# A change to a kernel

A Trainium2 kernel in raw Bass. Each change is traced through the code before it is run; then its result is given, and at the end why.

## The inputs

From the reference program:

~~~python
D_MODEL = 1024
BATCH = 1
SEQ = 512
DEPTH = 2
DEC_BATCH = 1
DEC_SEQ = 64
PAST_LEN = 512
CHUNK = 64
Q_BLOCK = 128
EPS = 1e-6
F32 = jnp.float32
RW_HEADS = 8
RW_HEAD_DIM = 64
RW_WIDTH = RW_HEADS * RW_HEAD_DIM
RW_DECAY_LORA = 64
RW_ICLR_LORA = 64
RW_GATE_LORA = 128
RW_SPLITS = (RW_WIDTH, RW_WIDTH, RW_WIDTH, RW_DECAY_LORA, RW_ICLR_LORA, RW_GATE_LORA)
RW_COLS = sum(RW_SPLITS)
RW_GN_EPS = 64e-5
SA_HEADS = 8
SA_KV_HEADS = 2
SA_HEAD_DIM = 64
SA_WIDTH = SA_HEADS * SA_HEAD_DIM
IDX_HEADS = 4
IDX_DIM = 64
TOPK_MAX = 256
ROPE_THETA = 500000.0
ROPE_DIM = SA_HEAD_DIM // 4
INDEX_SCALE = (IDX_DIM ** -0.5) * (IDX_HEADS ** -0.5)
SA_SPLITS = (SA_WIDTH, SA_KV_HEADS * SA_HEAD_DIM, SA_KV_HEADS * SA_HEAD_DIM, IDX_HEADS * IDX_DIM, IDX_DIM, IDX_HEADS)
SA_COLS = sum(SA_SPLITS)
RET_HEADS = 4
RET_HEAD_DIM = 128
RET_WIDTH = RET_HEADS * RET_HEAD_DIM
RET_ROPE_BASE = 10000.0
RET_COLS = 4 * RET_WIDTH
N_BRANCH = 3
GATE_COLS = N_BRANCH * D_MODEL
def setup_inputs(seed: int = 0) -> dict:
    key = jax.random.key(seed)
    ks = iter(jax.random.split(key, 32))
    nrm = lambda shape, scale: jax.random.normal(next(ks), shape, F32) * scale
    D = D_MODEL
    return {
        'x_prompt': nrm((BATCH, SEQ, D), 1.0),
        'x_sample': nrm((DEC_BATCH, DEC_SEQ, D), 1.0),
        'cache_dsa_k': nrm((DEPTH, DEC_BATCH, PAST_LEN, SA_KV_HEADS, SA_HEAD_DIM), 1.0),
        'cache_dsa_v': nrm((DEPTH, DEC_BATCH, PAST_LEN, SA_KV_HEADS, SA_HEAD_DIM), 1.0),
        'cache_dsa_ik': nrm((DEPTH, DEC_BATCH, PAST_LEN, IDX_DIM), 1.0),
        'state_rwkv': nrm((DEPTH, DEC_BATCH, RW_HEADS, RW_HEAD_DIM, RW_HEAD_DIM), 1.0),
        'state_rwkv_shift': nrm((DEPTH, DEC_BATCH, RW_COLS), 1.0),
        'state_ret': nrm((DEPTH, DEC_BATCH, RET_HEADS, RET_HEAD_DIM, RET_HEAD_DIM), 1.0),
        'norm1_g': 1.0 + nrm((DEPTH, D), 0.05),
        'w_in': nrm((DEPTH, D, IN_COLS), D ** -0.5),
        'rwkv_mu': jax.random.uniform(next(ks), (DEPTH, RW_COLS), F32),
        'rwkv_w0': nrm((DEPTH, RW_WIDTH), 0.5),
        'rwkv_w2': nrm((DEPTH, RW_DECAY_LORA, RW_WIDTH), 0.5 * RW_DECAY_LORA ** -0.5),
        'rwkv_a0': nrm((DEPTH, RW_WIDTH), 0.1),
        'rwkv_a2': nrm((DEPTH, RW_ICLR_LORA, RW_WIDTH), 0.5 * RW_ICLR_LORA ** -0.5),
        'rwkv_g2': nrm((DEPTH, RW_GATE_LORA, RW_WIDTH), RW_GATE_LORA ** -0.5),
        'rwkv_k_k': 0.85 + nrm((DEPTH, RW_WIDTH), 0.1),
        'rwkv_k_a': 1.0 + nrm((DEPTH, RW_WIDTH), 0.1),
        'rwkv_r_k': nrm((DEPTH, RW_HEADS, RW_HEAD_DIM), 0.1),
        'rwkv_lnx_g': 1.0 + nrm((DEPTH, RW_WIDTH), 0.05),
        'w_br_rwkv': nrm((DEPTH, RW_WIDTH, D), RW_WIDTH ** -0.5),
        'w_br_dsa': nrm((DEPTH, SA_WIDTH, D), SA_WIDTH ** -0.5),
        'w_br_ret': nrm((DEPTH, RET_WIDTH, D), RET_WIDTH ** -0.5),
        'w_o': nrm((DEPTH, D, D), D ** -0.5),
        'norm2_g': 1.0 + nrm((DEPTH, D), 0.05),
        'w_up': nrm((DEPTH, D, D_FF), D ** -0.5),
        'w_down': nrm((DEPTH, D_FF, D), D_FF ** -0.5),
        'final_norm_g': 1.0 + nrm((D,), 0.05),
    }
def setup_inputs(seed=0):
    import zlib
    import numpy as np
    out = dict(_drawn_inputs(seed))
    spreads = {}
    factors = {'rwkv_lnx_g': 2.915}
    for name, (base, spread) in spreads.items():
        noise = np.random.default_rng([zlib.crc32(name.encode()), seed]).standard_normal(out[name].shape)
        drawn = base * np.exp(spread * noise) if base else spread * noise
        out[name] = __import__('jax').numpy.asarray(drawn.astype(out[name].dtype))
    for name, factor in factors.items():
        out[name] = (out[name] * factor).astype(out[name].dtype)
    return out
~~~

## The kernel

This version passes the check below. Parts that the changes do not touch are left out, as marked.

~~~python
from contextlib import ExitStack
import numpy as np
import concourse.bass as bass
from concourse import mybir
F32 = mybir.dt.float32
F32R = mybir.dt.float32r
ALU = mybir.AluOpType
ACT = mybir.ActivationFunctionType
EXP_LN = "natural_log_exp_and_others"
P = 128
DEPTH = 2
D = 1024
KT = D // P
TP, TS = 512, 64
T = TP + TS
HALF = T // 2
TX = T + 1
SX = TP + 1
C = 64
# ... lines 20 to 23 left out
SA_SCALE = 64 ** -0.5
IDX_SCALE = (64 ** -0.5) * (4 ** -0.5)
RET_SCALE = 128 ** -0.5
NEG = -1e30
FILL, MARK, EDGE = -3.0e38, -3.4e38, -3.2e38
TOPK_P = min(256, TP // 4)
TOPK_S = min(256, (TP + TS) // 4)
FF = 4
N_RET, N_SA, N_RW, N_GATE = 16, 9, 14, 24
T_RET = 0
T_SA = T_RET + N_RET
T_RW = T_SA + N_SA
T_GATE = T_RW + N_RW
T_SPARE = T_GATE + N_GATE
T_BR = T_SPARE + 1
# ... lines 39 to 41 left out
RAW, SPLIT = 4, 2
assert NT % RAW == 0 and NT % SPLIT == 0
U_BR = T_BR
U_WO = U_BR + 24
# ... lines 46 to 66 stand in the diff
    return at * total // sum(shares), (at + BODY_SHARE[body]) * total // sum(shares)
def done(first, end):
    return range(first // KT, end // KT)
PARAMS = {}
for _name, _n in (("g1", 8), ("g2", 8), ("mu", 14), ("w0", 4), ("a0", 4), ("k_k", 4), ("k_a", 4),
                  ("r_k", 4), ("lnx", 4), ("shift", 14)):
    PARAMS[_name] = (sum(v[1] for v in PARAMS.values()), _n)
# ... lines 74 to 80 left out
        self.sem, self.runs, self.names = sem, runs, list(names)
    def at(self, name, layer, run=0):
# ... lines 83 to 85 left out
def free_before(u, layer, back=0):
    same = [w for w in range(NU) if w != T_SPARE and buffer_of(w) == buffer_of(u)]
    return layer * len(same) + (sum(1 for w in same if w < u) + START + back)
def used_after(t, layer, half=0):
# ... lines 90 to 92 left out
def build(nc, dr, outs):
    with ExitStack() as ctx:
        def sb(name, shape, dt=F32):
            return ctx.enter_context(nc.sbuf_tensor(name, shape, dt))
        def sem(name):
            return ctx.enter_context(nc.semaphore(name))
# ... lines 99 to 105 left out
        ysa = y_mix[:, 0:4, :]
        yret = y_mix[:, 4:8, :]
        cst = sb("cst", [P, 5 * P])
        ident, ones, blk, rot_sa, rot_ret = (cst[:, P * i:P * i + P] for i in range(5))
# ... lines 110 to 114 left out
        WORDS_B = 21184
        with nc.sbuf_tensor("region_b", [P, WORDS_B], F32) as region_b:
# ... lines 117 to 152 left out
        shift_out = cw(28)
        gate_dsa = ra[:, 2 * T:4 * T].rearrange("p (a b) -> p a b", b=T)
        cs = Carve()
        cs.at = cw.at
        qi = ra[:, 0:2 * T].rearrange("p (a b) -> p a b", b=T)
        kd = cs(2, T + TP)
        ki = cs(T + TP)
        v_new, v_old = cs(5, P), cs(4, P)
        wi = cs(5, 4)
        k_rope, v_ch = cs(T), cs(T)
# ... lines 163 to 175 stand in the diff
        lora_g = cw(512)
# ... lines 177 to 179 left out
        sq_t, clamped = pt[:, :, 0:TX], cw(4, TX)
        z_at = WORDS_B - 512
        assert cw.at <= z_at
        cw.at = w_at
# ... lines 184 to 189 left out
        cw.at = z_at
# ... lines 191 to 193 left out
        cp = Carve()
        cp.at = w_at
# ... lines 196 to 201 left out
        dense = [ctx.enter_context(nc.psum_tensor(f"dense{i}", [P, 1024], F32)) for i in range(2)]
        mix = [ctx.enter_context(nc.psum_tensor(f"mix{i}", [P, 1024], F32)) for i in range(2)]
# ... lines 204 to 215 stand in the diff
        gate_ready, out_stored = sem("gate_ready"), sem("out_stored")
        w_loaded = [sem(f"w_loaded{i}") for i in range(RAW)]
        w_high, w_split, w_used = sem("w_high"), sem("w_split"), sem("w_used")
        dense_free = [sem("dense_free0"), sem("dense_free1")]
        sq_ready, ssq_ready, rs_ready, act_ready = sem("sq_ready"), sem("ssq_ready"), sem("rs_ready"), sem("act_ready")
        normed, high_ready = sem("normed"), sem("high_ready")
        rope_raw, rope_rot, rope_done = sem("rope_raw"), sem("rope_rot"), sem("rope_done")
        ret_sig = sem("ret_sig")
        ret_pe = Steps(sem("ret_pe"), R5, ["turned", "gram", "state"])
        ret_dve = Steps(sem("ret_dve"), R5, ["staged", "k_tm", "scores"])
        ret_act = Steps(sem("ret_act"), R5, ["v_tm", "out"])
# ... lines 227 to 233 stand in the diff
        at_turned_sb, at_out = sem("at_turned_sb"), sem("at_out")
        shift_act, shift_dve = sem("shift_act"), sem("shift_dve")
# ... lines 236 to 240 left out
        rw_pe = Steps(sem("rw_pe"), R5, ["gram", "turned"]
                      + [f"{k}_{n}_{h}" for n in range(last + 1) for k in ("m1", "x") for h in (0, 1)])
        rw_act = Steps(sem("rw_act"), R5, ["lt", "v_tm", "turned"] + [f"m1_{n}_{h}" for n, h in lev])
# ... lines 244 to 306 left out
        def _(pe):
            def acc(out, lhsT, rhs, start, stop):
                return nc.tensor.matmul(out, lhsT, rhs, start=start, stop=stop, skip_group_check=True)
            def wide(out, lhsT, rhs, width, start=True, stop=True):
                acc(out[:, 0:512], lhsT, rhs[:, 0:512], start, stop)
                return acc(out[:, 512:width], lhsT, rhs[:, 512:width], start, stop)
# ... lines 313 to 321 left out
            def dense_tile(slot, buffer, split_count, free_count, hi, lo, k0=0, ks=KT, half=0, fresh=None, used=2):
# ... lines 323 to 325 left out
                for k in range(ks):
                    if fresh:
                        fresh(k)
                    mm = dense_slice(buf, slot, hi, lo, half * ks + k, k0 + k, k == 0, k == ks - 1)
# ... lines 330 to 333 left out
            def fill(l, t0, slices):
                for s in range(*slices):
                    t, k = t0 + s // KT, s % KT
                    buffer = buffer_of(t)
                    if k == 0:
                        pe.wait_ge(w_split, l * NT + (t + 1))
                        pe.wait_ge(dense_free[buffer], free_before(t, l))
                    mm = dense_slice(dense[buffer], t % SPLIT, act_hi, act_lo, k, k, k == 0, k == KT - 1)
                    if k == KT - 1:
                        mm.then_inc(w_used, 4 if t == T_SPARE - 1 else 2)
            def sum_squares(n):
                for k in range(KT):
                    pe.wait_ge(sq_ready, n * KT + k + 1)
# ... lines 347 to 355 stand in the diff
                first = 4 * i
                def early(n):
                    nonlocal first
                    if i < 4:
                        fill(l, T_SA, (first, first + n))
                        first += n
# ... lines 362 to 365 left out
                for h in range(4):
                    mm = nc.tensor.transpose(bank[1][0:n, h * P:(h + 1) * P], v_st[:, h, 0:n], ident)
                mm.then_inc(ret_pe.sem, 1)
                for h in range(4):
                    mm = acc(bank[2][0:n, h * P:h * P + n], k_st[:, h, 0:n], q_st[:, h, 0:n], True, True)
# ... lines 371 to 381 left out
                pe.wait_ge(ret_dve.sem, ret_dve.at("scores", l, i))
# ... lines 383 to 429 left out
                                pe.wait_ge(rw_act.sem, rw_act.at("turned", l, f))
# ... lines 431 to 534 left out
            def passed():
                pe.sem_inc(waited_pe, 1)
            pe.wait_ge(in_const, 48)
            sum_squares(0)
            with pe.Fori(0, DEPTH) as l:
                for t in range(N_RET):
                    fresh = (lambda k: pe.wait_ge(act_ready, l * (2 * KT) + k + 1)) if t == 0 else None
                    tile(l, T_RET + t, T_RET + t, act_hi, act_lo, fresh=fresh)
                    if 1 <= t <= 8:
                        rotate(l, t - 1, rot_ret, t_raw)
# ... lines 545 to 547 left out
                pe.wait_ge(ret_state, l * C9 + C9)
# ... lines 549 to 630 stand in the diff
                        pe.wait_ge(lora_dve.sem, lora_dve.at(f"clamp{j - 2}", l))
                    wide(dense[j % 2], blk, sq_t[:, j % 2, :], TX).then_inc(lora_pe.sem, 1)
                pe.wait_ge(in_rw, l * 48 + 48)
                for j in range(4):
                    w_ps, a_ps = (mix, dense)[j % 2]
# ... lines 636 to 688 left out
        def _(act):
            def op(out, in_, func, **kw):
                return nc.scalar.activation(out, in_, func, **kw)
# ... lines 692 to 716 left out
                act.wait_ge(ret_pe.sem, ret_pe.at("turned", l, i))
# ... lines 718 to 735 left out
                    act.wait_ge(rw_pe.sem, rw_pe.at("turned", l, f - 1))
# ... lines 737 to 749 left out
                        act.wait_ge(rw_pe.sem, rw_pe.at("turned", l, f))
# ... lines 751 to 824 left out
            with act.Fori(0, DEPTH) as l:
# ... lines 826 to 833 left out
                for t in range(N_RET):
                    if t < 8 and t >= 2:
                        act.wait_ge(rope_done, l * 16 + (t - 1))
                    buf = taken(l, T_RET + t, T_RET + t)
                    free = dense_free[t % 2]
                    if t < 8:
                        op(halves(t_raw[:, t % 2, :]), buf, ACT.Copy, scale=1.0 if t < 4 else RET_SCALE).then_inc(rope_raw, 1)
                        act.wait_ge(rope_raw, l * 16 + (t + 1))
                        act.sem_inc(free, 1)
                    elif t < 12:
# ... lines 844 to 849 stand in the diff
                act.dma_start(layer_of(outs["st_ret_p"], l).rearrange("p (h e) -> p h e", e=P), st0[:, :, :]).then_inc(out_stored, 16)
# ... lines 851 to 859 left out
                def post_rs(h):
# ... lines 861 to 863 left out
                    root(t_cos[:, h % 2, :], mix[h % 2], T, 1.0 / P, 0).then_inc(post_act.sem, 1)
                for name in post_act.names:
# ... lines 866 to 872 stand in the diff
                                      layer_of(dr["k_old"], l)[kv * C:kv * C + C, :]).then_inc(in_sa, 16)
# ... lines 874 to 883 stand in the diff
                    if n is not None:
                        op(halves(s_raw[:, n % 2, :]), buf, ACT.Copy).then_inc(rope_raw, 1)
                        act.wait_ge(rope_raw, l * 16 + (n + 1))
                    else:
                        op(halves(v_ch), buf, ACT.Copy).then_inc(sa_v, 1)
# ... lines 889 to 900 stand in the diff
                        if f >= N_RW:
                            gates_away(l, T_RW, [f], gate_dsa)
                            continue
                        u = T_RW + f
                        buf = taken(l, u, u)
                        if f >= 2:
                            act.wait_ge(shift_dve, l * N_RW + (f - 1))
# ... lines 908 to 952 stand in the diff
                act.wait_ge(out_stored, l * OUTS + 80)
                act.dma_start(lora_wa, layer_of(dr["lora_wa"], l)).then_inc(in_rw, 16)
# ... lines 955 to 961 stand in the diff
                        act.wait_ge(lora_dve.sem, lora_dve.at(f"kk0_{j}", l))
# ... lines 963 to 1039 left out
        def _(dve):
            v = nc.vector
            def settle():
                v.drain()
            def passed():
                dve.sem_inc(waited_dve, 1)
# ... lines 1046 to 1059 left out
            def rope(l, n, raw, tc, tr, cos, sin, dst, rows=P):
                s = slice(0, rows)
# ... lines 1062 to 1068 stand in the diff
                ch = l * C9 + 2 * i
# ... lines 1070 to 1075 left out
                dve.wait_ge(ret_pe.sem, ret_pe.at("turned", l, i))
# ... lines 1077 to 1120 left out
                        dve.wait_ge(rw_pe.sem, rw_pe.at("turned", l, f))
# ... lines 1122 to 1166 left out
            with dve.Fori(0, DEPTH) as l:
# ... lines 1168 to 1173 left out
                for h in range(4):
                    u = 12 + h
                    dve.wait_ge(ret_sig, l * 4 + (h + 1))
                    v.tensor_tensor(halves(rg[:, h, :]), out_of(dense[u % 2]), halves(rg[:, h, :]), ALU.mult).then_inc(dense_free[u % 2], 1)
                settle()
                with dve.Fori(0, 4) as i:
                    retention_step(l, i, P, st0, st1, st0)
                retention_step(l, 4, C, st_s, st1, None)
                for h in range(4):
                    dve.wait_ge(post_act.sem, post_act.at(f"rs{h}", l))
                    v.tensor_tensor(t_rot[:, h % 2, :], yret[:, h, :], t_cos[:, h % 2, :], ALU.mult)
# ... lines 1185 to 1204 stand in the diff
                def token_shift(tiles):
                    for t in tiles:
                        if t >= N_RW:
                            continue
# ... lines 1209 to 1262 stand in the diff
                        v.reciprocal(stat[0:n, half, 3:4], stat[0:n, half, 2:3])
                        settle()
# ... lines 1265 to 1273 stand in the diff
                    dve.wait_ge(gate_stored[p], l * (16 * N_GATE // 2) + 16 * GATES_DSA // 2)
# ... lines 1275 to 1279 left out
                for j in range(4):
                    dve.wait_ge(lora_pe.sem, lora_pe.at(f"ssq{j}", l))
                    v.tensor_scalar(clamped[:, j, :], dense[j % 2][:, 0:TX], 1e-24, None, ALU.max).then_inc(lora_dve.sem, 1)
# ... lines 1283 to 1391 left out
    half = len(freqs)
    cos, sin = np.ones((rows, T), np.float32), np.zeros((rows, T), np.float32)
    for h in range(0, rows, width):
        for part in (0, half):
# ... lines 1396 to 1430 left out
def weight_tiles(w):
    n = w.shape[1] // P
    return w.reshape(KT, P, n, P).transpose(2, 1, 0, 3).reshape(n, P, KT * P)
def kernel(**inputs):
# ... lines 1435 to 1441 left out
    stream = []
    for l in range(DEPTH):
# ... lines 1444 to 1450 stand in the diff
        for c in range(FF):
            stream.append(weight_tiles(a["w_up"][l][:, c * D:(c + 1) * D]))
            stream.append(weight_tiles(a["w_down"][l][c * D:(c + 1) * D, :]))
    arrays["stream"] = np.ascontiguousarray(np.concatenate(stream, 0))
# ... lines 1455 to 1467 left out
    dr = {k: nc.dram_tensor(f"in_{k}", v.shape, mybir.dt.from_np(v.dtype), kind="ExternalInput").ap()
# ... lines 1469 to 1477 left out
    kv = lambda n, s: o[n][:, :, s].transpose(0, 2, 1).reshape(DEPTH, 1, -1, 2, C)
    ik = lambda s: o["ik_new"][:, :, s].transpose(0, 2, 1)[:, None]
    rw = lambda n: o[n].reshape(DEPTH, 2, C, 4, C).transpose(0, 3, 1, 4, 2).reshape(DEPTH, 1, 8, C, C)
    ret = lambda n: o[n].reshape(DEPTH, P, 4, P).transpose(0, 2, 1, 3)[:, None]
    shift = lambda i: o["shift"][:, :, 14 * i:14 * i + 14].transpose(0, 2, 1).reshape(DEPTH, 1, 1792)
    pr, sa = slice(0, TP), slice(TP, T)
# ... lines 1484 to 1486 left out
~~~

## The check

Each version is built for the chip and then run in the instruction-level simulator with its race detector on. The run must end, and the outputs must be finite and agree with the reference within bounds. A version can fail by a data race, a semaphore race, a deadlock, NaN or inf, wrong values, a read of memory that it has not written, or a refusal by the build. The simulator fills memory that was never written with NaN and refuses most reads of bytes that still belong to an earlier tile.

## Change 1, to the kernel above

~~~diff
--- before.py
+++ after.py
@@ -46,21 +46,30 @@
 U_MLP = U_WO + KT
 NU = U_MLP + FF * 2 * KT
 assert NU % 2 == 0
+SA_ROTARY = {1: 8, 2: 9, 3: 10, 5: 11, 6: 12, 7: 13, 8: 14}
+SA_STEP = {0: 8, 1: 9, 2: 10, 4: 11, 5: 12, 6: 13, 7: 14, 8: 15}
+SA_ORDER = (6, 7, 8, 5, 4, 0, 1, 2, 3)
 GATES_DSA = 6
-FILL_TOPK = (0, 18, 20, 20, 22)
-FILL_HEAD = (1, 1)
 T_GATE_RW = T_GATE + GATES_DSA
-assert GATES_DSA % 2 == 0 and sum(FILL_TOPK) + 5 * 8 * sum(FILL_HEAD) == (N_RW + GATES_DSA) * KT
+FILL_STEP = ((3, 2), (3, 3), (3, 2), (2, 2), (0, 0))
+assert GATES_DSA % 2 == 0 and sum(map(sum, FILL_STEP)) * 8 == (N_RW + GATES_DSA) * KT
+IX_KEYS = (0, 256, 384, 512, 576)
+IX_PIECES = ((), ((0, 256),), ((0, 384),), ((0, 512),), ((0, 288), (288, 576)))
+IX_HEADS = [(b, i) for b in range(1, 5) for i in range(4)]
+N_PIECES = sum(len(IX_PIECES[b]) for b, i in IX_HEADS)
+ROUNDS = (0, TOPK_P // 8, TOPK_P // 8, TOPK_P // 8, TOPK_S // 8)
+STEP_ROUNDS = {}
+for _b, _steps in ((2, range(0, 8)), (3, range(8, 16)), (4, range(16, 32))):
+    for _i, _s in enumerate(_steps):
+        STEP_ROUNDS[_s] = (_b, ROUNDS[_b] * _i // len(_steps), ROUNDS[_b] * (_i + 1) // len(_steps))
+SA_ROUNDS = {12: (0, 4), 13: (4, 8), 14: (8, 12), 15: (12, 16)}
 STEP_CHUNKS = (2, 2, 2, 2, 1)
 RW_BODIES = ((0, None), (1, 0), (2, 1), (3, 2), (4, 3), (None, 4))
 BODY_STAGES = (12, 18, 18, 18, 18, 3)
 BODY_SHARE = (3, 2, 2, 2, 2, 2)
-def fill_range(b, h=None, part=0):
-    first = sum(FILL_TOPK[:b]) + b * 8 * sum(FILL_HEAD)
-    if h is None:
-        return first, first + FILL_TOPK[b]
-    first += FILL_TOPK[b] + h * sum(FILL_HEAD) + (FILL_HEAD[0] if part else 0)
-    return first, first + FILL_HEAD[part]
+def fill_range(b, h, part):
+    first = 8 * sum(map(sum, FILL_STEP[:b])) + h * sum(FILL_STEP[b]) + (FILL_STEP[b][0] if part else 0)
+    return first, first + FILL_STEP[b][part]
 def body_range(body, stage):
     total, shares = (N_GATE - GATES_DSA) * KT, [n * w for n, w in zip(BODY_STAGES, BODY_SHARE)]
     at = sum(shares[:body]) + stage * BODY_SHARE[body]
@@ -163,13 +172,17 @@
         top8 = cs(8)
         prob_t = cs(2, 512)
         stat = cs(2, 4)
+        xw = x[:, :, :].rearrange("p a b -> p (a b)")
+        ix_score = [None] + [xw[:, sum(IX_KEYS[:b]):sum(IX_KEYS[:b + 1])] for b in range(1, 5)]
+        x_at = sum(IX_KEYS)
+        relu_sb = xw[:, x_at:x_at + 2 * T].rearrange("p (a b) -> p a b", b=T)
+        bias0 = xw[:, x_at + 2 * T:x_at + 2 * T + P]
+        s_tab = xw[:, x_at + 2 * T + P:x_at + 4 * T + P]
+        s_cos, s_sin = s_tab[:, 0:T], s_tab[:, T:2 * T]
+        sa_bias = [bias0] + ix_score[1:]
         s_at = cs.at
-        s_cos, s_sin = cs(T), cs(T)
-        s_tab = region_b[:, cs.at - 2 * T:cs.at]
         s_raw, s_tcos, s_trot = cs(2, T), cs(2, T), cs(2, T)
         cs.at = s_at
-        relu_sb = cs(2, T)
-        score, bias = cs(T), cs(T)
         logit, prob = cs(2, T), cs(2, T)
         a_b = cw(4, TX)
         cum = cw(4, NC * 65)
@@ -204,12 +217,14 @@
         r_ps, y_ps, z_ps = (dense[1][:, 256 * i:256 * i + 256] for i in range(3))
         u_ps = r_ps
         bank = [mix[0][:, 0:512], mix[0][:, 512:1024], mix[1][:, 0:512], mix[1][:, 512:1024]]
+        turned = [bank[1], bank[3]]
         gate_dram = nc.dram_tensor("gate_scratch", (N_GATE, P, T), F32, kind="Internal").ap()
         x_dram = nc.dram_tensor("x_scratch", (P, KT, T), F32, kind="Internal").ap()
         y_dram = nc.dram_tensor("y_scratch", (P, KT, T), F32, kind="Internal").ap()
         R5, C9 = 5, NC
         in_x, in_const, in_par = sem("in_x"), sem("in_const"), sem("in_par")
-        in_ret, in_sa, in_rw, in_g2 = sem("in_ret"), sem("in_sa"), sem("in_rw"), sem("in_g2")
+        in_ret, in_tab, in_sa = sem("in_ret"), sem("in_tab"), sem("in_sa")
+        in_rw, in_g2 = sem("in_rw"), sem("in_g2")
         gate_stored = [sem("gate_stored0"), sem("gate_stored1")]
         in_gate = [sem(f"in_gate{i}") for i in range(3)]
         x_away, y_away, x_back, y_back = sem("x_away"), sem("y_away"), sem("x_back"), sem("y_back")
@@ -227,7 +242,8 @@
         ret_cross, ret_state = sem("ret_cross"), sem("ret_state")
         post_act = Steps(sem("post_act"), 1, ["sq0", "sq1", "rs0", "sq2", "rs1", "sq3", "rs2", "rs3"])
         post_pe, post_dve = sem("post_pe"), sem("post_dve")
-        sa_v, sa_pe, sa_act, sa_dve = sem("sa_v"), sem("sa_pe"), sem("sa_act"), sem("sa_dve")
+        sa_v, sa_pe, sa_act = sem("sa_v"), sem("sa_pe"), sem("sa_act")
+        ix_keys, sa_wi, kd_ready = sem("ix_keys"), sem("sa_wi"), sem("kd_ready")
         ix_pe, ix_act, ix_dve = sem("ix_pe"), sem("ix_act"), sem("ix_dve")
         at_scores, at_logits, at_exp, at_probs = sem("at_scores"), sem("at_logits"), sem("at_exp"), sem("at_probs")
         at_turned, at_values = sem("at_turned"), sem("at_values")
@@ -347,9 +363,11 @@
                     wide(mix[0], ones, n_sq[:, k % 2, :], T, k == 0, k == KT - 1).then_inc(ssq_ready, 1)
             def rotate(l, n, mat, src):
                 pe.wait_ge(rope_raw, l * 16 + (n + 1))
-                if n >= 2:
+                if n >= 8:
+                    pe.wait_ge(rope_done, l * 16 + n)
+                elif n >= 2:
                     pe.wait_ge(rope_done, l * 16 + (n - 1))
-                wide(mix[n % 2], mat, src[:, n % 2, :], T).then_inc(rope_rot, 1)
+                wide(mix[n % 2 if n < 8 else 0], mat, src[:, n % 2, :], T).then_inc(rope_rot, 1)
             def retention_step(l, i, n, s_in, s_mid):
                 ch = l * C9 + 2 * i
                 chunks = n // C
@@ -549,82 +567,109 @@
                 for h in range(4):
                     pe.wait_ge(post_act.sem, post_act.at(f"sq{h}", l))
                     wide(mix[h % 2], ones, t_raw[:, h % 2, :], T).then_inc(post_pe, 1)
-                rotary = {0: 8, 1: 9, 2: 10, 3: 11, 4: 12, 6: 13, 7: 14, 8: 15}
+                piece = 0
                 for t in range(N_SA):
                     if t >= 2:
                         tile(l, T_SA + t, T_SA + t, act_hi, act_lo)
                     if t == 0:
                         pe.wait_ge(post_dve, l * 4 + 4)
-                    if t - 1 in rotary:
-                        rotate(l, rotary[t - 1], rot_sa, s_raw)
+                    if t == 3:
+                        pe.wait_ge(rope_raw, l * 16 + 11)
+                        for b in range(5):
+                            n = P if b < 4 else C
+                            mm = acc(bank[3][0:n, 4 * b:4 * b + 4], s_raw[:, 0, b * P:b * P + n],
+                                          ident[:, C:C + 4], True, True)
+                        mm.then_inc(sa_pe, 1)
+                    if t in SA_ROTARY:
+                        rotate(l, SA_ROTARY[t], rot_sa, s_raw)
+                    if t == 4:
+                        pe.wait_ge(sa_v, l + 1)
+                        pe.wait_ge(sa_wi, l + 1)
+                        passed()
+                        for b in range(5):
+                            n, at = (P if b < 4 else C), (b % 4) * P
+                            mm = nc.tensor.transpose(bank[2 + b // 4][0:n, at:at + P], v_ch[:, b * P:b * P + n], ident)
+                        mm.then_inc(sa_pe, 1)
+                    if t >= 5:
+                        b = t - 4
+                        n, t0 = (P if b < 4 else C), b * P
+                        if b == 1:
+                            pe.wait_ge(ix_keys, l + 1)
+                            pe.wait_ge(sa_act, l + 1)
+                        if b == 4:
+                            pe.wait_ge(in_sa, l * 112 + 112)
+                        for i in range(4):
+                            rows = slice((i % 2) * C, (i % 2) * C + C)
+                            for lo, hi in IX_PIECES[b]:
+                                if piece >= 2:
+                                    pe.wait_ge(ix_act, l * N_PIECES + (piece - 1))
+                                passed()
+                                out = bank[2 + piece % 2][0:n, 0:hi - lo]
+                                lhsT = qi[rows, i // 2, t0:t0 + n]
+                                if b < 4:
+                                    mm = acc(out, lhsT, ki[rows, lo:hi], True, True)
+                                elif lo == 0:
+                                    mm = acc(out, lhsT, ki[rows, T:T + hi], True, True)
+                                else:
+                                    acc(out[:, 0:TP - lo], lhsT, ki[rows, T + lo:T + TP], True, True)
+                                    mm = acc(out[:, TP - lo:hi - lo], lhsT, ki[rows, TP:T], True, True)
+                                mm.then_inc(ix_pe, 1)
+                                piece += 1
                 rotate(l, 15, rot_sa, s_raw)
-                pe.wait_ge(sa_v, l + 1)
+                def scores(b, h):
+                    n, t0 = (P if b < 4 else C), b * P
+                    half, run = h % 2, b * 8 + h
+                    rows = slice(half * C, half * C + C)
+                    if run >= 2:
+                        pe.wait_ge(at_logits, l * 40 + (run - 1))
+                        passed()
+                    lhsT, keys_t = ysa[rows, h // 2, t0:t0 + n], kd[rows, h // 4, :]
+                    if b < 4:
+                        mm = acc(mix[half][0:n, 0:(b + 1) * P], lhsT, keys_t[:, 0:(b + 1) * P], True, True)
+                    else:
+                        acc(dense[half][0:n, 0:512], lhsT, keys_t[:, T:T + TP], True, True)
+                        mm = acc(dense[half][0:n, 512:T], lhsT, keys_t[:, TP:T], True, True)
+                    mm.then_inc(at_scores, 1)
                 pe.wait_ge(rope_done, l * 16 + 16)
+                pe.wait_ge(kd_ready, l + 1)
                 passed()
-                for src, at in ((v_ch, 0), (s_raw[:, 1, :], 2)):
-                    for b in range(5):
-                        n = P if b < 4 else C
-                        out = bank[at][0:n, b * P:(b + 1) * P] if b < 4 else bank[at + 1][0:n, 0:P]
-                        mm = nc.tensor.transpose(out, src[:, b * P:b * P + n], ident)
-                mm.then_inc(sa_pe, 1)
-                pe.wait_ge(sa_dve, l + 1)
-                pe.wait_ge(sa_act, l + 1)
-                pe.wait_ge(in_sa, l * 128 + 128)
+                scores(0, 0)
+                pe.wait_ge(ix_act, l * N_PIECES + N_PIECES)
+                passed()
+                scores(0, 1)
                 for b in range(5):
-                    n, t0 = (P if b < 4 else C), b * P
-                    keys = (b + 1) * P if b < 4 else T
+                    n, keys = (P, (b + 1) * P) if b < 4 else (C, T)
                     nb = (keys + P - 1) // P
-                    def against(out, lhsT, keys_t, half):
-                        rows = slice(half * C, half * C + C)
-                        if b < 4:
-                            return acc(out[0:n, 0:keys], lhsT, keys_t[rows, 0:keys], True, True)
-                        acc(out[0:n, 0:512], lhsT, keys_t[rows, T:T + TP], True, True)
-                        return acc(out[0:n, 512:T], lhsT, keys_t[rows, TP:T], True, True)
-                    if b:
-                        pe.wait_ge(at_out, l * 40 + (b * 8))
-                        passed()
-                        for i in range(4):
-                            if i >= 2:
-                                pe.wait_ge(ix_act, l * 16 + (b - 1) * 4 + i - 1)
-                                passed()
-                            half = i % 2
-                            against(mix[half], qi[half * C:half * C + C, i // 2, t0:t0 + n], ki, half).then_inc(ix_pe, 1)
-                        fill(l, T_RW, fill_range(b))
-                        pe.wait_ge(ix_act, l * 16 + b * 4)
-                        passed()
-                    def scores(h):
-                        half, run = h % 2, b * 8 + h
-                        if h >= 2:
-                            pe.wait_ge(at_out, l * 40 + (run - 1))
-                            passed()
-                        against(mix[half], ysa[half * C:half * C + C, h // 2, t0:t0 + n],
-                                kd[:, h // 4, :], half).then_inc(at_scores, 1)
-                    scores(0)
                     for h in range(8):
                         half, run = h % 2, b * 8 + h
-                        if h < 7:
-                            scores(h + 1)
-                        fill(l, T_RW, fill_range(b, h, 0))
                         pe.wait_ge(at_probs, l * 40 + (run + 1))
+                        if run >= 2:
+                            pe.wait_ge(at_out, l * 40 + (run - 1))
                         passed()
                         for kb in range(nb):
                             w = min(P, keys - kb * P)
-                            mm = nc.tensor.transpose(mix[half][0:w, kb * n:(kb + 1) * n],
+                            mm = nc.tensor.transpose(turned[half][0:w, kb * n:(kb + 1) * n],
                                                      prob[0:n, half, kb * P:kb * P + w], ident[0:n, 0:n])
                         mm.then_inc(at_turned, 1)
-                        fill(l, T_RW, fill_range(b, h, 1))
+                        if run + 2 < 40 and not 30 <= run < 32:
+                            scores((run + 2) // 8, (run + 2) % 8)
+                        fill(l, T_RW, fill_range(b, h, 0))
                         pe.wait_ge(at_turned_sb, l * 40 + (run + 1))
                         passed()
                         for kb in range(nb):
                             w = min(P, keys - kb * P)
                             vv = v_new[:, kb, :] if b < 4 else v_old[:, kb, :] if kb < 4 else v_new[:, 4, :]
-                            mm = acc(mix[half][half * C:half * C + C, 768:768 + n],
+                            mm = acc(turned[half][half * C:half * C + C, 0:n],
                                      vv[0:w, (h // 4) * C:(h // 4) * C + C],
                                      prob_t[0:w, half, kb * n:(kb + 1) * n], kb == 0, kb == nb - 1)
                         mm.then_inc(at_values, 1)
-                pe.wait_ge(dense_free[0], free_before(T_GATE_RW, l))
-                pe.wait_ge(dense_free[1], free_before(U_BR + 1, l))
-                passed()
+                        fill(l, T_RW, fill_range(b, h, 1))
+                        if run == 31:
+                            pe.wait_ge(dense_free[0], free_before(T_GATE_RW, l))
+                            pe.wait_ge(dense_free[1], free_before(U_BR + 1, l))
+                            passed()
+                            scores(4, 0)
+                            scores(4, 1)
                 for j in range(4):
                     pe.wait_ge(lora_act.sem, lora_act.at(f"sq{j}", l))
                     if j >= 2:
@@ -844,6 +889,9 @@
                         op(halves(rv[:, t - 8, :]), buf, ACT.Copy).then_inc(free, 1)
                     else:
                         op(halves(rg[:, t - 12, :]), buf, ACT.Sigmoid).then_inc(ret_sig, 1)
+                    if t == 8:
+                        act.wait_ge(x_away, l * 16 + 16)
+                        act.dma_start(s_tab, dr["s_tab"]).then_inc(in_tab, 16)
                 with act.Fori(0, 4) as i:
                     retention_step(l, i, P)
                 act.wait_ge(ret_state, l * C9 + 8)
@@ -866,7 +914,6 @@
                     (post_sq if name.startswith("sq") else post_rs)(int(name[-1]))
                 act.wait_ge(post_dve, l * 4 + 4)
                 act.wait_ge(out_stored, l * OUTS + 32)
-                act.dma_start(s_tab, dr["s_tab"]).then_inc(in_sa, 16)
                 for kv in range(2):
                     for half in range(2):
                         act.dma_start(kd[half * C:half * C + C, kv, T:T + TP],
@@ -874,10 +921,14 @@
                 for half in range(2):
                     act.dma_start(ki[half * C:half * C + C, T:T + TP], layer_of(dr["ik_old"], l)).then_inc(in_sa, 16)
                 act.dma_start(v_old[:, :, :], layer_of(dr["v_old"], l).rearrange("p (b e) -> p b e", e=P)).then_inc(in_sa, 16)
-                rotary = {0: 8, 1: 9, 2: 10, 3: 11, 4: 12, 6: 13, 7: 14, 8: 15}
+                piece = 0
                 for t in range(N_SA):
                     u = T_SA + t
-                    n = rotary.get(t)
+                    n = SA_STEP.get(t)
+                    if t == 5:
+                        act.wait_ge(sa_pe, l * 2 + 2)
+                        op(v_new[:, 0:4, :], bank[2].rearrange("p (b e) -> p b e", e=P), ACT.Copy)
+                        op(v_new[0:C, 4, :], bank[3][0:C, 0:P], ACT.Copy).then_inc(sa_act, 1)
                     if n is not None:
                         act.wait_ge(rope_done, l * 16 + (n - 1))
                     buf = taken(l, u, u)
@@ -889,12 +940,21 @@
                         act.wait_ge(sa_v, l + 1)
                         act.dma_start(layer_of(outs["v_new"], l), v_ch).then_inc(out_stored, 16)
                     act.sem_inc(dense_free[u % 2], 1)
+                    if t >= 5:
+                        b = t - 4
+                        n = P if b < 4 else C
+                        for i in range(4):
+                            head = (b - 1) * 4 + i
+                            if head >= 2:
+                                act.wait_ge(ix_dve, l * 16 + (head - 1))
+                            for lo, hi in IX_PIECES[b]:
+                                act.wait_ge(ix_pe, l * N_PIECES + (piece + 1))
+                                op(relu_sb[0:n, i % 2, lo:hi], bank[2 + piece % 2][0:n, 0:hi - lo], ACT.Relu,
+                                   scale=IDX_SCALE).then_inc(ix_act, 1)
+                                piece += 1
                 act.wait_ge(rope_done, l * 16 + 16)
                 act.dma_start(layer_of(outs["k_new"], l), k_rope).then_inc(out_stored, 16)
                 act.dma_start(layer_of(outs["ik_new"], l), ki[0:C, 0:T]).then_inc(out_stored, 16)
-                act.wait_ge(sa_pe, l + 1)
-                op(v_new[:, 0:4, :], bank[0].rearrange("p (b e) -> p b e", e=P), ACT.Copy)
-                op(v_new[0:C, 4, :], bank[1][0:C, 0:P], ACT.Copy).then_inc(sa_act, 1)
                 nc.scalar.preload_act_table_set(EXP_LN)
                 def filled(tiles):
                     for f in tiles:
@@ -908,45 +968,41 @@
                         op(pt[:, f % 2, 1:HALF + 1], buf[:, 0, :], ACT.Copy)
                         op(pt[:, f % 2, HALF + 1:TP + 1], buf[:, 1, 0:TP - HALF], ACT.Copy)
                         op(pt[:, f % 2, TP + 1:TP + 2], pr("shift", f), ACT.Copy)
+                        op(shift_out[:, f:f + 15:14], buf[:, 1, TP - HALF - 1:HALF:C], ACT.Copy)
                         op(pt[:, f % 2, TP + 2:TX + 1], buf[:, 1, TP - HALF:HALF], ACT.Copy).then_inc(shift_act, 1)
                         act.wait_ge(shift_act, l * N_RW + (f + 1))
                         act.sem_inc(dense_free[u % 2], 1)
+                def exps(b, h):
+                    n, keys = (P, (b + 1) * P) if b < 4 else (C, T)
+                    half, run = h % 2, b * 8 + h
+                    act.wait_ge(at_logits, l * 40 + (run + 1))
+                    if run >= 2:
+                        act.wait_ge(at_turned, l * 40 + (run - 1))
+                    op(prob[0:n, half, 0:keys], logit[0:n, half, 0:keys], ACT.Exp,
+                       bias=stat[0:n, half, 1:2], accum_out=stat[0:n, half, 2:3]).then_inc(at_exp, 1)
+                exps(0, 0)
                 for b in range(5):
                     n, t0 = (P if b < 4 else C), b * P
                     keys = (b + 1) * P if b < 4 else T
                     nb = (keys + P - 1) // P
-                    if b:
-                        for i in range(4):
-                            at = l * 16 + (b - 1) * 4 + i
-                            act.wait_ge(ix_pe, at + 1)
-                            if i >= 2:
-                                act.wait_ge(ix_dve, at - 1)
-                            op(relu_sb[0:n, i % 2, 0:keys], mix[i % 2][0:n, 0:keys], ACT.Relu,
-                               scale=IDX_SCALE).then_inc(ix_act, 1)
-                    def exps(h):
-                        half, run = h % 2, b * 8 + h
-                        act.wait_ge(at_logits, l * 40 + (run + 1))
-                        if h >= 2:
-                            act.wait_ge(at_turned, l * 40 + (run - 1))
-                        op(prob[0:n, half, 0:keys], logit[0:n, half, 0:keys], ACT.Exp,
-                           bias=stat[0:n, half, 1:2], accum_out=stat[0:n, half, 2:3]).then_inc(at_exp, 1)
-                    filled(done(*fill_range(b)))
-                    exps(0)
                     for h in range(8):
                         half, run = h % 2, b * 8 + h
-                        filled(done(*fill_range(b, h, 0)))
                         act.wait_ge(at_turned, l * 40 + (run + 1))
                         if b < 4:
-                            op(prob_t[:, half, 0:nb * n], mix[half][:, 0:nb * n], ACT.Copy).then_inc(at_turned_sb, 1)
+                            op(prob_t[:, half, 0:nb * n], turned[half][:, 0:nb * n], ACT.Copy).then_inc(at_turned_sb, 1)
                         else:
-                            op(prob_t[:, half, 0:4 * n], mix[half][:, 0:4 * n], ACT.Copy)
-                            op(prob_t[0:C, half, 4 * n:5 * n], mix[half][0:C, 4 * n:5 * n], ACT.Copy).then_inc(at_turned_sb, 1)
-                        if h < 7:
-                            exps(h + 1)
-                        filled(done(*fill_range(b, h, 1)))
+                            op(prob_t[:, half, 0:4 * n], turned[half][:, 0:4 * n], ACT.Copy)
+                            op(prob_t[0:C, half, 4 * n:5 * n], turned[half][0:C, 4 * n:5 * n],
+                               ACT.Copy).then_inc(at_turned_sb, 1)
+                        if run + 1 < 40 and run != 31:
+                            exps((run + 1) // 8, (run + 1) % 8)
+                        filled(done(*fill_range(b, h, 0)))
                         act.wait_ge(at_values, l * 40 + (run + 1))
                         rows = slice(half * C, half * C + C)
-                        op(ysa[rows, h // 2, t0:t0 + n], mix[half][rows, 768:768 + n], ACT.Copy).then_inc(at_out, 1)
+                        op(ysa[rows, h // 2, t0:t0 + n], turned[half][rows, 0:n], ACT.Copy).then_inc(at_out, 1)
+                        filled(done(*fill_range(b, h, 1)))
+                        if run == 31:
+                            exps(4, 0)
                 nc.scalar.drain()
                 act.wait_ge(at_out, l * 40 + 40)
                 act.dma_start(y_dram, y_mix[:, :, :]).then_inc(y_away, 16)
@@ -955,7 +1011,7 @@
                 act.dma_start(lora_g, layer_of(dr["lora_g"], l)).then_inc(in_g2, 16)
                 act.dma_start(cmask, dr["cmask"]).then_inc(in_rw, 16)
                 act.dma_start(Z1, layer_of(dr["st_rw"], l)).then_inc(in_rw, 16)
-                act.wait_ge(shift_dve, l * N_RW + N_RW)
+                act.wait_ge(shift_act, l * N_RW + N_RW)
                 act.dma_start(layer_of(outs["shift"], l), shift_out).then_inc(out_stored, 16)
                 def kk_squares(tiles):
                     for j in tiles:
@@ -1062,7 +1118,7 @@
                 dve.wait_ge(rope_raw, l * 16 + (n + 1))
                 v.tensor_tensor(tc[s, n % 2, :], raw[s, n % 2, :], cos[s], ALU.mult)
                 dve.wait_ge(rope_rot, l * 16 + (n + 1))
-                v.tensor_tensor(tr[s, n % 2, :], mix[n % 2][s, 0:T], sin[s], ALU.mult)
+                v.tensor_tensor(tr[s, n % 2, :], mix[n % 2 if n < 8 else 0][s, 0:T], sin[s], ALU.mult)
                 settle()
                 v.tensor_tensor(dst, tc[s, n % 2, :], tr[s, n % 2, :], ALU.add).then_inc(rope_done, 1)
             def retention_step(l, i, n, s_in, s_mid, s_out):
@@ -1185,20 +1241,53 @@
                     settle()
                     v.tensor_tensor(yret[:, h, :], t_rot[:, h % 2, :], rg[:, h, :], ALU.mult).then_inc(post_dve, 1)
                 dve.wait_ge(out_stored, l * OUTS + 32)
-                dve.wait_ge(in_sa, l * 128 + 128)
+                dve.wait_ge(in_tab, l * 16 + 16)
+                v.memset(bias0, 0.0)
+                settle()
+                v.memset(bias0[0:C, C:P], NEG)
+                def topk(b, first, end):
+                    n, sc = (P if b < 4 else C), sa_bias[b][0:P if b < 4 else C, :]
+                    for r in range(first, end):
+                        v.max(out=top8[0:n], in_=sc)
+                        settle()
+                        v.match_replace(out=sc, in_to_replace=top8[0:n], in_values=sc, imm_value=MARK)
+                        settle()
+                    if end == ROUNDS[b]:
+                        v.tensor_scalar(sc, sc, EDGE, NEG, ALU.is_gt, ALU.mult)
+                        settle()
+                piece = 0
                 for n in range(8, 16):
-                    rows = C if n == 15 else P
-                    dst = ysa[:, n - 8, :] if n < 12 else k_rope if n == 12 else qi[:, n - 13, :] if n < 15 else ki[0:C, 0:T]
+                    rows = C if n == 10 else P
+                    dst = qi[:, n - 8, :] if n < 10 else ki[0:C, 0:T] if n == 10 else k_rope if n == 11 else ysa[:, n - 12, :]
                     rope(l, n, s_raw, s_tcos, s_trot, s_cos, s_sin, dst, rows)
-                settle()
-                for kv in range(2):
-                    for half in range(2):
-                        v.tensor_copy(kd[half * C:half * C + C, kv, 0:T], k_rope[kv * C:kv * C + C])
-                v.tensor_copy(ki[C:P, 0:T], ki[0:C, 0:T])
-                dve.wait_ge(sa_pe, l + 1)
-                v.tensor_copy(wi[:, 0:4, :], bank[2].rearrange("p (b e) -> p b e", e=P)[:, :, C:C + 4])
-                v.tensor_copy(wi[0:C, 4, :], bank[3][0:C, C:C + 4]).then_inc(sa_dve, 1)
-                settle()
+                    if n == 10:
+                        settle()
+                        v.tensor_copy(ki[C:P, 0:T], ki[0:C, 0:T]).then_inc(ix_keys, 1)
+                        dve.wait_ge(sa_pe, l * 2 + 1)
+                        v.tensor_copy(wi[:, 0:4, :], bank[3][:, 0:16].rearrange("p (b e) -> p b e", e=4))
+                        v.tensor_copy(wi[0:C, 4, :], bank[3][0:C, 16:20]).then_inc(sa_wi, 1)
+                    if n == 11:
+                        settle()
+                        for kv in range(2):
+                            for half in range(2):
+                                cp = v.tensor_copy(kd[half * C:half * C + C, kv, 0:T], k_rope[kv * C:kv * C + C])
+                        cp.then_inc(kd_ready, 1)
+                    if n >= 12:
+                        b = n - 11
+                        nq, keys = (P if b < 4 else C), IX_KEYS[b]
+                        for i in range(4):
+                            piece += len(IX_PIECES[b])
+                            dve.wait_ge(ix_act, l * N_PIECES + piece)
+                            rel, hw, sc = relu_sb[0:nq, i % 2, 0:keys], wi[0:nq, b, i:i + 1], ix_score[b][0:nq, :]
+                            if i == 0:
+                                v.tensor_scalar(sc, rel, hw, None, ALU.mult).then_inc(ix_dve, 1)
+                            else:
+                                v.scalar_tensor_tensor(sc, rel, hw, sc, ALU.mult, ALU.add).then_inc(ix_dve, 1)
+                            settle()
+                        if b < 4:
+                            v.memset(ix_score[b][0:C, keys - C:keys], FILL)
+                            settle()
+                        topk(1, *SA_ROUNDS[n])
                 v.memset(pt[:, :, 0:1], 0.0)
                 settle()
                 shifted = [a[:, j, :] for a in (a_r, a_k, a_v) for j in range(4)] + [xwa, xg]
@@ -1209,54 +1298,26 @@
                         cur = pt[:, t % 2, :]
                         dve.wait_ge(shift_act, l * N_RW + (t + 1))
                         v.tensor_tensor(d_t, cur[:, 0:TX], cur[:, 1:TX + 1], ALU.subtract)
-                        v.tensor_copy(shift_out[:, t:t + 15:14], cur[:, TP:TX + 1:65])
                         settle()
                         v.scalar_tensor_tensor(shifted[t], d_t, pr("mu", t), cur[:, 1:TX + 1], ALU.mult,
                                                ALU.add).then_inc(shift_dve, 1)
                         settle()
+                def logits(b, h):
+                    n, keys = (P, (b + 1) * P) if b < 4 else (C, T)
+                    half, run = h % 2, b * 8 + h
+                    dve.wait_ge(at_scores, l * 40 + (run + 1))
+                    if run >= 2:
+                        dve.wait_ge(at_exp, l * 40 + (run - 1))
+                    passed()
+                    v.tensor_tensor_reduce(logit[0:n, half, 0:keys], (mix if b < 4 else dense)[half][0:n, 0:keys], sa_bias[b][0:n, 0:keys],
+                                           SA_SCALE, -3.0e38, ALU.add, ALU.max, stat[0:n, half, 0:1])
+                    settle()
+                    v.tensor_scalar(stat[0:n, half, 1:2], stat[0:n, half, 0:1], -1.0, None,
+                                    ALU.mult).then_inc(at_logits, 1)
+                logits(0, 0)
+                arrived = []
                 for b in range(5):
-                    n = P if b < 4 else C
-                    keys = (b + 1) * P if b < 4 else T
-                    if b == 0:
-                        v.memset(bias[:, 0:P], 0.0)
-                        settle()
-                        v.memset(bias[0:C, C:P], NEG)
-                        settle()
-                    else:
-                        for i in range(4):
-                            dve.wait_ge(ix_act, l * 16 + (b - 1) * 4 + i + 1)
-                            rel, hw = relu_sb[0:n, i % 2, 0:keys], wi[0:n, b, i:i + 1]
-                            sc = score[0:n, 0:keys]
-                            if i == 0:
-                                v.tensor_scalar(sc, rel, hw, None, ALU.mult).then_inc(ix_dve, 1)
-                            else:
-                                v.scalar_tensor_tensor(sc, rel, hw, sc, ALU.mult, ALU.add).then_inc(ix_dve, 1)
-                            settle()
-                        if b < 4:
-                            v.memset(score[0:C, keys - C:keys], FILL)
-                            settle()
-                        rounds = (TOPK_P if b < 4 else TOPK_S) // 8
-                        with dve.Fori(0, rounds // 2):
-                            for _ in range(2):
-                                v.max(out=top8[0:n], in_=sc)
-                                settle()
-                                v.match_replace(out=sc, in_to_replace=top8[0:n], in_values=sc, imm_value=MARK)
-                                settle()
-                        v.tensor_scalar(bias[0:n, 0:keys], sc, EDGE, NEG, ALU.is_gt, ALU.mult)
-                        settle()
-                    def logits(h):
-                        half, run = h % 2, b * 8 + h
-                        dve.wait_ge(at_scores, l * 40 + (run + 1))
-                        if h >= 2:
-                            dve.wait_ge(at_exp, l * 40 + (run - 1))
-                        passed()
-                        v.tensor_tensor_reduce(logit[0:n, half, 0:keys], mix[half][0:n, 0:keys], bias[0:n, 0:keys],
-                                               SA_SCALE, -3.0e38, ALU.add, ALU.max, stat[0:n, half, 0:1])
-                        settle()
-                        v.tensor_scalar(stat[0:n, half, 1:2], stat[0:n, half, 0:1], -1.0, None,
-                                        ALU.mult).then_inc(at_logits, 1)
-                    token_shift(done(*fill_range(b)))
-                    logits(0)
+                    n, keys = (P, (b + 1) * P) if b < 4 else (C, T)
                     for h in range(8):
                         half, run = h % 2, b * 8 + h
                         dve.wait_ge(at_exp, l * 40 + (run + 1))
@@ -1265,9 +1326,17 @@
                         v.tensor_scalar(prob[0:n, half, 0:keys], prob[0:n, half, 0:keys], stat[0:n, half, 3:4], None,
                                         ALU.mult).then_inc(at_probs, 1)
                         if h < 7:
-                            logits(h + 1)
-                        token_shift(done(*fill_range(b, h, 0)))
-                        token_shift(done(*fill_range(b, h, 1)))
+                            logits(b, h + 1)
+                        if run in STEP_ROUNDS:
+                            topk(*STEP_ROUNDS[run])
+                        token_shift(arrived)
+                        arrived = [t for part in (0, 1) for t in done(*fill_range(b, h, part))]
+                        if run == 31:
+                            token_shift(arrived)
+                            arrived = []
+                        if h == 7 and b < 4:
+                            logits(b + 1, 0)
+                token_shift(arrived)
                 dve.wait_ge(at_out, l * 40 + 40)
                 dve.wait_ge(out_stored, l * OUTS + 80)
                 for p in range(2):
@@ -1444,7 +1513,7 @@
         w = a["w_in"][l]
         rw, sa, ret, gate = np.split(w, [1792, 2884, 4932], 1)
         pad = lambda m, n: np.concatenate([m, np.zeros((m.shape[0], n), m.dtype)], 1)
-        stream += [weight_tiles(ret), weight_tiles(pad(sa, 60)), weight_tiles(rw), weight_tiles(pad(gate, P))]
+        stream += [weight_tiles(ret), weight_tiles(pad(sa, 60))[list(SA_ORDER)], weight_tiles(rw), weight_tiles(pad(gate, P))]
         br = np.stack([a[n][l] for n in ("w_br_rwkv", "w_br_dsa", "w_br_ret")])
         stream.append(br.reshape(3, 4, P, 4, 2, P).transpose(3, 0, 2, 4, 1, 5).reshape(12, P, 8 * P))
         stream.append(weight_tiles(a["w_o"][l]))
~~~

### Trace

1. Hunks in order.
 - Constants: `SA_ROTARY`, `SA_STEP`, `SA_ORDER` reorder the nine SA tiles. `FILL_STEP` replaces the fill tables. `IX_PIECES`, `N_PIECES`, `ROUNDS` and `STEP_ROUNDS` split the indexer and top-k.
 - Space: `ix_score`, `relu_sb`, `bias0` and `s_tab` move into `x`. `logit`/`prob` now overlay `s_raw`/`s_tcos`.
 - PSUM and semaphores: `turned` = banks 1 and 3. New `in_tab`, `ix_keys`, `sa_wi`, `kd_ready`; `sa_dve` is gone.
 - PE: rotations with n >= 8 all use `mix[0]`. Weights-for-index, v transposes and indexer pieces go inside the SA tile loop, and `rotate(l, 15...)` stays after it. Attention scores run ahead; b = 4 scores use `dense`.
 - ACT: `s_tab` load at t == 8, v copy at t == 5, relus inside the tile loop, `exps` reordered, `shift_out` written by ACT.
 - DVE: rope reads `mix[0]`; indexer follows each rope for n >= 12; top-k rounds are spread out; `logits` and `token_shift` are reordered.
 - Host: SA weight tiles permuted by `SA_ORDER`.

2. Do the tables agree? The reordered tiles are 6,7 (index queries), 8 (index key and weights), 5 (v), 4 (k), 0..3 (q). `SA_STEP` gives n = 8,9,10, none, 11, 12..15. DVE destinations are `qi` for 8,9, `ki` for 10, `k_rope` for 11 and `ysa` for 12..15. These match. The fill total is (5+6+5+4+0)*8 = 160 = 20*8, so the assertion holds.

3. Does the scratch fit in `x`? `sum(IX_KEYS)` = 1728; plus 1152 for relu, 128 for `bias0` and 1152 for the tables gives 4160 of 8*576 = 4608 words. ACT waits `x_away` before `dma_start(s_tab...)`, and DVE waits `in_tab` before `memset(bias0, 0.0)`, so both engines write after the store of `x`. The issue of that store and the reload of `x` are in lines left out.

4. Counts of `in_sa`: four kd loads, two ki and one v_old make 7*16 = 112, which is what PE waits for at b == 4. `in_tab` is 16 per layer. Both agree.

5. Are the index weights and v safe? At t == 3 PE waits `rope_raw` l*16+11, so n = 10 is in `s_raw[:, 0]`. It multiplies by `ident[:, C:C+4]` into bank 3 columns 0..19. DVE waits `sa_pe` l*2+1, copies `wi` and increments `sa_wi`. PE waits that before its v transposes reach bank 3, then `sa_pe` becomes 2. ACT waits 2 at t == 5, copies both banks and raises `sa_act`. PE waits for that before piece 0. No stale or overlapping access appears here.

6. Single rotation bank: n = 9 waits `rope_done` l*16+9, meaning ropes 0..8 are finished, so `mix[0]` has been read. The same holds for n = 10..15. The PE write cannot meet a DVE read.

7. Now the three-engine loop, first trip, l = 0, t = 5, b = 1. PE does tile 5, `rotate(11)`, then pieces 0..3. Pieces 2 and 3 wait `ix_act` 1 and 2. ACT relus for heads 0 and 1 need no `ix_dve`. PE therefore gets past piece 3 to t = 6. ACT head 2 waits `ix_dve` 1. DVE must first finish rope(12), which waits `rope_rot` 13, given by PE at t = 6 through `rotate(12)`. PE is free to reach it. This trip moves on.

8. Middle trip, t = 7, b = 3, pieces 8..11. Piece 11 waits `ix_act` 10, i.e. heads 8 and 9 are through. ACT head 8 waits `ix_dve` 7 and head 9 waits 8, both from b = 2, which DVE does after rope(13). `rotate(13)` was issued at t = 7 before the pieces. PE reaches t = 8, where `rotate(14)` lifts `rope_rot` to 15, and DVE can do rope(14) and heads 8..11. `ix_dve` reaches 12.

9. Last trip, t = 8, b = 4. Here `IX_PIECES[4]` has two entries per head, so the pieces are 12..19:
 - head 12: 12,13
 - head 13: 14,15
 - head 14: 16,17
 - head 15: 18,19
 
 Does PE still get out of the loop without DVE? PE piece 18 executes `pe.wait_ge(ix_act, l * N_PIECES + (piece - 1))`, i.e. `ix_act` >= 17. Relus of pieces 0..15 give 16. The 17th is piece 16, the first half of head 14.

10. ACT before head 14: `act.wait_ge(ix_dve, l * 16 + (head - 1))` needs 13. Heads 0..11 give 12, so the DVE must have consumed head 12, b = 4, i = 0. On DVE that is in iteration n = 15, whose first statement is `rope(l, n, ...)`. Inside it stands `dve.wait_ge(rope_rot, l * 16 + (n + 1))`, i.e. 16. The printed `rotate` calls give 8 from the retention tiles and n = 8..14 from `SA_ROTARY`, which is 15. The sixteenth is `rotate(l, 15, rot_sa, s_raw)`, placed after the `for t` loop, hence after piece 19 on the PE queue.

11. The cycle closes:
 - PE at piece 18 waits for ACT's relu of piece 16.
 - ACT at head 14 waits for DVE's head 12.
 - DVE in rope(15) waits for PE's `rotate(15)`.
 - `rotate(15)` sits behind piece 18.
 
 Could another increment help? `ix_act` is raised only by the relus, `ix_dve` only by the two indexer operations, and `rope_rot` only by `rotate`. None has a second source in the printed code. DVE cannot skip ahead of its wait, since each engine runs its own stream in order. The one-piece trips escaped because four pieces need only two relus; eight pieces need six. The cycle does not depend on timing, and it is met in layer 0.

12. Remaining places, briefly. `scores(0, 1)` waits all 20 relus before using bank 2. For b = 4, `dense` is entered only after both `dense_free` waits at run 31. `logit` over `s_raw` is written after rope(15) has finished. `shift_out` moves to ACT, and its store waits `shift_act` 14. `match_replace` in place on `sc` follows a settle after `max`. The local name `cp` on DVE is assigned before `cp.then_inc(kd_ready, 1)`. None of these is reached before step 11 except the x scratch, which step 3 covers.

13. Weighing: the operands printed are legal in form, and no race was found before t = 8. The cycle among `ix_act`, `ix_dve` and `rope_rot` is certain on every schedule and comes first. The forecast is that the run stops with PE, ACT and DVE waiting on each other in the first layer's last SA tile.

Verdict before the run: it deadlocks (chance of passing: 3 in 100).

### Result

The version deadlocked.

~~~text
DeadlockException: Deadlock detected!
simulate(): machine quiescent with 6 timeline(s) still parked — deadlock:
  Core 0: PE waits for ACT, ACT waits for DVE, DVE waits for PE.
  The program has branches, so an instruction said to be still to come may never run.
  Core 0: PE is stuck at I-2066 (EventSemaphore, just before kernel.py:325): ix_act (Sem153) is 16 and must be >= 17. ACT I-10354 (Activation, kernel.py:736) adds 1 on each pass of its loop, and ACT is stuck in that loop at I-10454; 19 more instructions would add to it.
  Core 0: ACT is stuck at I-10454 (RegisterAlu, just before kernel.py:736): ix_dve (Sem154) is 12 and must be >= 13. DVE I-12490 (TensorScalarPtr, kernel.py:1283) adds 1 on each pass of its loop, and DVE is stuck in that loop at I-12620; 15 more instructions would add to it.
  Core 0: DVE is stuck at I-12620 (TensorTensor, kernel.py:1121): rope_rot (Sem135) is 15 and must be >= 16. PE I-360 (Matmult, kernel.py:325) adds 1 on each pass of its loop, and PE is stuck in that loop at I-2066; 15 more instructions would add to it.
  Core 0: SP is stuck at I-14626 (FusedRegOps, just before kernel.py:300): w_split (Sem124) is 27 and must be >= 28. PL I-155 (TensorTensor, kernel.py:315) adds 1 on each pass of its loop, and PL is stuck in that loop at I-178; 3 more instructions would add to it.
  Core 0: PL is stuck at I-178 (EventSemaphore, just before kernel.py:312): w_used (Sem125) is 50 and must be >= 52. PE I-301 (Matmult, kernel.py:325) adds 2 on each pass of its loop, and PE is stuck in that loop at I-2066; 110 more instructions would add to it.
~~~

## Trying a fix

Step 11 found this cycle: PE holds `ix_act` at 16 of 17, ACT `ix_dve` at 12 of 13, DVE `rope_rot` at 15 of 16. The repair must issue `rotate(l, 15, rot_sa, s_raw)` before piece 18; ahead of the b = 4 pieces is simplest.

~~~diff
--- before.py
+++ after.py
@@ -599,4 +599,5 @@
                         if b == 4:
                             pe.wait_ge(in_sa, l * 112 + 112)
+                            rotate(l, 15, rot_sa, s_raw)
                         for i in range(4):
                             rows = slice((i % 2) * C, (i % 2) * C + C)
@@ -616,5 +617,4 @@
                                 mm.then_inc(ix_pe, 1)
                                 piece += 1
-                rotate(l, 15, rot_sa, s_raw)
                 def scores(b, h):
                     n, t0 = (P if b < 4 else C), b * P
~~~

The moved rotation needs `rope_raw` 16 and `rope_done` 15. Tile 8 and `rotate(14)` are already issued, and pieces 8 to 11 suffice for ACT and DVE to get there, so no new cycle arises. It writes `mix[0]`, while the pieces use `mix[1]`; the count stays 16 per layer. The main risk is a fault the deadlock hid, such as the left-out reload of `x` meeting the scratch now kept there. Chance of passing: 77 in 100.

The patched version passed the check.

The run confirms that issuing the rotation before the b = 4 pieces removes the cycle; the patched version was not run on a chip. "must issue `rotate(l, 15, rot_sa, s_raw)` before piece 18" is too strong: DVE could instead consume head 12 before `rope(l, n, ...)` at n = 15. The moved rotation also makes the b = 4 pieces wait for `rope_raw` 16, ACT's copy of tile 8. Its wait for rope 14 adds nothing: piece 12 already needs `ix_act` 11, the relu of head 10, which waits for `ix_dve` 9, and DVE raises that only after `rope` at n = 14. The forecast's risk about `x` rested on left-out lines.

## Why change 1 failed

The deciding rule comes from the code: each engine's stream is in order, and each of the three semaphores has no other source in the printed code. A wait must not stand ahead of an instruction on its own queue that the awaited increment depends on.

Before the change, all eight SA ropes and their rotations were finished before the first indexer piece, so no relu or indexer step depended on a rotation still to come.

A chip would hang too: the waits are unsatisfiable, which the Trainium skill's hang-debugging page lists as a cause of hangs.

The trace in hindsight. The verdict was right. Steps 9 to 11 decided it, and all three waits they name recur in the message.

Step 12 is false in "None of these is reached before step 11 except the x scratch". `cp.then_inc(kd_ready, 1)` runs at n = 11, and `topk(1, *SA_ROUNDS[n])` with its `match_replace` runs at n = 12 to 14, all before rope 15.

Step 3 leaned on left-out lines for the store and reload of `x`. The patched version keeps that layout and passed, which settles the doubt for the check only. No second fault showed.

To carry over. When pipelined work is split into more pieces per trip over a fixed number of buffers, recount how many results of the same trip the producer must wait for, and whether the consumer supplies them only after a signal that the producer issues behind those pieces.
